# A change to a kernel

A Trainium2 kernel in Tile. Each change is traced through the code before it is run; then its result is given, and at the end why.

## The inputs

From the reference program:

~~~python
D_MODEL = 1024
BATCH = 1
SEQ = 1024
DEPTH = 2
N_MIXERS = 2
N_GLA = (DEPTH + 1) // 2
N_DIFF = DEPTH // 2
GLA_HEADS = 4
GLA_DK = D_MODEL // 2
GLA_DV = D_MODEL
GLA_HK = GLA_DK // GLA_HEADS
GLA_HV = GLA_DV // GLA_HEADS
GLA_GATE_RANK = 16
GLA_TAU = 16.0
GLA_CHUNK = 64
DIFF_HEADS = 8
DIFF_HEAD_DIM = D_MODEL // (2 * DIFF_HEADS)
Q_BLOCK = 128
D_FF = -(-8 * D_MODEL // (3 * 256)) * 256
NORM_EPS = 1e-6
SUBLN_EPS = 1e-5
kernel_name = "hybrid_gla_diffattn_swiglu"
_drawn_inputs = setup_inputs
def setup_inputs(seed: int = 0) -> dict:
    key = jax.random.key(seed)
    ks = jax.random.split(key, 20)
    D = D_MODEL
    def w(k, shape, fan_in):
        return jax.random.normal(k, shape, jnp.float32) * fan_in ** -0.5
    def gain(k, shape):
        return 1.0 + 0.02 * jax.random.normal(k, shape, jnp.float32)
    gla_in_w = 2 * GLA_DK + 2 * GLA_DV
    return {
        "x": jax.random.normal(ks[0], (BATCH, SEQ, D), jnp.float32),
        "gla_w_in": w(ks[1], (N_GLA, D, gla_in_w), D),
        "gla_w_gate_a": w(ks[2], (N_GLA, D, GLA_GATE_RANK), D),
        "gla_w_gate_b": w(ks[3], (N_GLA, GLA_GATE_RANK, GLA_DK), GLA_GATE_RANK),
        "gla_b_gate": 0.1 * jax.random.normal(ks[4], (N_GLA, GLA_DK), jnp.float32),
        "gla_norm": gain(ks[5], (N_GLA, GLA_HV)),
        "gla_w_out": w(ks[6], (N_GLA, GLA_DV, D), GLA_DV),
        "diff_w_in": w(ks[7], (N_DIFF, D, 3 * D), D),
        "diff_lam_q1": 0.1 * jax.random.normal(ks[8], (N_DIFF, DIFF_HEAD_DIM), jnp.float32),
        "diff_lam_k1": 0.1 * jax.random.normal(ks[9], (N_DIFF, DIFF_HEAD_DIM), jnp.float32),
        "diff_lam_q2": 0.1 * jax.random.normal(ks[10], (N_DIFF, DIFF_HEAD_DIM), jnp.float32),
        "diff_lam_k2": 0.1 * jax.random.normal(ks[11], (N_DIFF, DIFF_HEAD_DIM), jnp.float32),
        "diff_norm": gain(ks[12], (N_DIFF, 2 * DIFF_HEAD_DIM)),
        "diff_w_out": w(ks[13], (N_DIFF, D, D), D),
        "norm_mixer": gain(ks[14], (DEPTH, D)),
        "norm_ffn": gain(ks[15], (DEPTH, D)),
        "ffn_w_in": w(ks[16], (DEPTH, D, 2 * D_FF), D),
        "ffn_w_out": w(ks[17], (DEPTH, D_FF, D), D_FF),
        "norm_final": gain(ks[18], (D,)),
    }
def setup_inputs(seed=0):
    import zlib
    import numpy as np
    out = dict(_drawn_inputs(seed))
    spreads = {}
    factors = {'gla_norm': 3.797,
     'diff_lam_k1': 8.0,
     'diff_lam_q2': 8.0,
     'diff_norm': 6.419,
     'norm_ffn': 2.761,
     'norm_final': 2.902}
    for name, (base, spread) in spreads.items():
        noise = np.random.default_rng([zlib.crc32(name.encode()), seed]).standard_normal(out[name].shape)
        drawn = base * np.exp(spread * noise) if base else spread * noise
        out[name] = __import__('jax').numpy.asarray(drawn.astype(out[name].dtype))
    for name, factor in factors.items():
        out[name] = (out[name] * factor).astype(out[name].dtype)
    return out
~~~

## The kernel

This version passes the check below.

~~~python
import math
from contextlib import ExitStack
import concourse.bass as bass
import concourse.tile as tile
from concourse import mybir
from concourse._compat import with_exitstack
F32 = mybir.dt.float32
F32R = mybir.dt.float32r
BF16 = mybir.dt.bfloat16
U8 = mybir.dt.uint8
AF = mybir.ActivationFunctionType
ALU = mybir.AluOpType
AX = mybir.AxisListType
P = 128
S = 1024
D = 1024
KD = D // P
NH = 2
HT = S // NH
GH = 4
CPH = HT // P
DH = 8
DFT = 22
LEVELS = (64, 32, 16, 8, 4, 2, 1)
LAMBDA_INIT = 0.8 - 0.6 * math.exp(-0.3 * 1)
def merge(main, filler):
    if not main:
        return list(filler)
    out, done = [], 0
    n, k = len(main), len(filler)
    for i, f in enumerate(main):
        out.append(f)
        upto = (i + 1) * k // n
        out.extend(filler[done:upto])
        done = upto
    return out
def emit(steps):
    for f in steps:
        f()
@with_exitstack
def trunk_kernel(ctx: ExitStack, tc: tile.TileContext, xT, gin, gv, ga, gb, gout,
                 din, dv, dout, fin, fout, vecs, lamv, outT):
    nc = tc.nc
    mm = nc.tensor.matmul
    const = ctx.enter_context(tc.tile_pool(name="const", bufs=1))
    xpool = ctx.enter_context(tc.tile_pool(name="xpool", bufs=1))
    hpool = ctx.enter_context(tc.tile_pool(name="hpool", bufs=1))
    wpool = ctx.enter_context(tc.tile_pool(name="wpool", bufs=4))
    tmp = ctx.enter_context(tc.tile_pool(name="tmp", bufs=2))
    psA = ctx.enter_context(tc.tile_pool(name="psA", bufs=3, space=bass.MemoryType.PSUM))
    ident = const.tile([P, P], F32, name="ident")
    identb = const.tile([P, P], BF16, name="identb")
    ones = const.tile([P, P], F32, name="ones")
    cmask = const.tile([P, P], BF16, name="cmask")
    vec = const.tile([P, 48], F32, name="vec")
    neglam = const.tile([P, 1], F32, name="neglam")
    gdiff = const.tile([P, 1], F32, name="gdiff")
    eps6 = const.tile([P, 1], F32, name="eps6")
    eps5 = const.tile([P, 1], F32, name="eps5")
    xt = [[xpool.tile([P, HT], F32, name=f"x{k}_{s}") for s in range(NH)] for k in range(KD)]
    for s in range(NH):
        for k in range(KD):
            nc.sync.dma_start(out=xt[k][s], in_=xT[k * P:(k + 1) * P, s * HT:(s + 1) * HT])
    nc.scalar.dma_start(out=vec, in_=vecs)
    nc.vector.memset(ones, 1.0)
    nc.vector.memset(eps6, 1e-6)
    nc.vector.memset(eps5, 1e-5)
    nc.gpsimd.affine_select(out=ident, in_=ones, pattern=[[-1, P]], base=0, channel_multiplier=1,
                            compare_op=ALU.is_equal, fill=0.0)
    nc.vector.tensor_copy(out=identb, in_=ident)
    nc.vector.memset(cmask, 0.0)
    nc.gpsimd.affine_select(out=cmask, in_=cmask, pattern=[[-1, P]], base=0, channel_multiplier=1,
                            compare_op=ALU.is_ge, fill=-1e30)
    dots = const.tile([P, 2], F32, name="dots")
    def lam_consts():
        lamb = tmp.tile([P, HT], F32, name="sq", bufs=2)[:, :256].rearrange("p (a b) -> p a b", a=4)
        nc.scalar.dma_start(out=lamb, in_=lamv.partition_broadcast(P))
        pr = tmp.tile([P, HT], F32, name="sq", bufs=2)[:, :128].rearrange("p (a b) -> p a b", a=2)
        for i in range(2):
            nc.vector.tensor_tensor(out=pr[:, i, :], in0=lamb[:, 2 * i, :], in1=lamb[:, 2 * i + 1, :], op=ALU.mult)
        nc.vector.reduce_sum(out=dots, in_=pr, axis=AX.X)
        nc.scalar.activation(out=dots, in_=dots, func=AF.Exp)
        nc.vector.tensor_tensor(out=neglam, in0=dots[:, 1:2], in1=dots[:, 0:1], op=ALU.subtract)
        nc.vector.tensor_scalar(out=neglam, in0=neglam, scalar1=-LAMBDA_INIT, scalar2=None, op0=ALU.add)
        nc.vector.tensor_scalar(out=gdiff, in0=vec[:, 42:43], scalar1=1.0 - LAMBDA_INIT, scalar2=None,
                                op0=ALU.mult)
    def load_w(src, pool=None):
        raw = wpool.tile([P, 1024], F32, name="wraw", bufs=2)
        pool = pool or wpool
        hi = pool.tile([P, 1024], F32R, name="whi")
        lo = pool.tile([P, 1024], F32R, name="wlo")
        nc.sync.dma_start(out=raw, in_=src)
        nc.scalar.copy(out=hi, in_=raw)
        nc.vector.tensor_tensor(out=lo, in0=raw, in1=hi.bitcast(F32), op=ALU.subtract)
        return hi, lo
    def split(hi, lo, src):
        ins = nc.scalar.copy(out=hi, in_=src)
        nc.vector.tensor_tensor(out=lo, in0=src, in1=hi.bitcast(F32), op=ALU.subtract)
        return ins
    def mm3(ps, ahi, alo, bhi, blo, start, stop):
        mm(ps, ahi, bhi, start=start, stop=False)
        mm(ps, ahi, blo, start=False, stop=False)
        mm(ps, alo, bhi, start=False, stop=stop)
    def rstd_of(sqsum, n, eps, pspool, tag):
        ps = pspool.tile([P, HT], F32, name="ps_n", tag=tag)
        mm(ps, ones, sqsum, start=True, stop=True)
        rs = tmp.tile([P, HT], F32, name="rs", bufs=1)
        t = tmp.tile([P, HT], F32, name="sq", bufs=2)
        nc.scalar.activation(out=rs, in_=ps, func=AF.Ln, scale=1.0 / n, bias=eps6 if eps == 1e-6 else eps5)
        nc.scalar.activation(out=rs, in_=rs, func=AF.Exp, scale=-0.5)
        nc.vector.scalar_tensor_tensor(out=t, in0=ps, scalar=n * eps, in1=rs, op0=ALU.add, op1=ALU.mult)
        nc.vector.scalar_tensor_tensor(out=t, in0=t, scalar=-0.5 / n, in1=rs, op0=ALU.mult, op1=ALU.mult)
        nc.vector.scalar_tensor_tensor(out=rs, in0=t, scalar=1.5, in1=rs, op0=ALU.add, op1=ALU.mult)
        return rs
    def rms_stats(s):
        acc = tmp.tile([P, HT], F32, name="sqacc", bufs=1)
        for k in range(KD):
            if k == 0:
                nc.scalar.activation(out=acc, in_=xt[k][s], func=AF.Square)
            else:
                sq = tmp.tile([P, HT], F32, name="sq", bufs=2)
                nc.scalar.activation(out=sq, in_=xt[k][s], func=AF.Square)
                nc.vector.tensor_tensor(out=acc, in0=acc, in1=sq, op=ALU.add)
        return rstd_of(acc, D, 1e-6, psA, "psA")
    hh = [[None] * NH for _ in range(KD)]
    hl = [[None] * NH for _ in range(KD)]
    def norm_h(gcol, s):
        rs = rms_stats(s)
        for k in range(KD):
            t = tmp.tile([P, HT], F32, name="sq", bufs=2)
            nc.vector.scalar_tensor_tensor(out=t, in0=xt[k][s], scalar=vec[:, gcol + k:gcol + k + 1],
                                           in1=rs, op0=ALU.mult, op1=ALU.mult)
            hh[k][s] = hpool.tile([P, HT], F32R, name=f"hh{k}_{s}")
            hl[k][s] = hpool.tile([P, HT], F32R, name=f"hl{k}_{s}")
            split(hh[k][s], hl[k][s], t)
    def h_of(s):
        return [hh[k][s] for k in range(KD)], [hl[k][s] for k in range(KD)]
    def proj_half(w, s, ps):
        hi, lo = w
        for k in range(KD):
            mm3(ps, hi[:, k * P:(k + 1) * P], lo[:, k * P:(k + 1) * P], hh[k][s], hl[k][s],
                k == 0, k == KD - 1)
    def proj_group(items, s):
        for k in range(KD):
            for (hi, lo), ps in items:
                mm3(ps, hi[:, k * P:(k + 1) * P], lo[:, k * P:(k + 1) * P], hh[k][s], hl[k][s],
                    k == 0, k == KD - 1)
    def out_half(wts, acts, s, m, pool=None):
        ps = psA.tile([P, HT], F32, name="psA") if pool is None else pool.tile([P, HT], F32, name="psF")
        n = len(wts)
        for i, ((hi, lo), (ah, al)) in enumerate(zip(wts, acts)):
            mm3(ps, hi[:, m * P:(m + 1) * P], lo[:, m * P:(m + 1) * P], ah, al, i == 0, i == n - 1)
        nc.vector.tensor_tensor(out=xt[m][s], in0=xt[m][s], in1=ps, op=ALU.add)
    norm_h(0, 0)
    with ExitStack() as pc:
        gp = pc.enter_context(tc.tile_pool(name="gp", bufs=1))
        psB = pc.enter_context(tc.tile_pool(name="psB", bufs=5, space=bass.MemoryType.PSUM))
        spare = {"s": None, "i": 0}
        def work():
            if spare["s"] is None:
                return gp.tile([P, HT], F32, name="u", bufs=6)
            i = spare["i"] = (spare["i"] + 1) % 22
            if i >= 16:
                return gp.tile([P, HT], F32, name="u", bufs=6)
            return hpool.tile([P, HT], F32, name="u", tag=f"h{'hl'[i % 2]}{i // 2}_{spare['s']}")
        gbt = gp.tile([P, 512], F32, name="gbt")
        nc.scalar.dma_start(out=gbt, in_=gb)
        attn = [gp.tile([P, HT], F32, name=f"attn{i}") for i in range(2)]
        g1 = [gp.tile([P, HT], F32, name=f"g1_{s}") for s in range(NH)]
        umat = gp.tile([P, P], F32, name="umat")
        masks = {}
        tl = {}
        def gate1(s):
            w = load_w(ga)
            ps = psA.tile([P, HT], F32, name="psA")
            proj_half(w, s, ps)
            nc.vector.tensor_copy(out=g1[s], in_=ps)
            nc.vector.memset(g1[s][32:33, :], 1.0)
        def build_masks():
            nc.gpsimd.memset(umat, 1.0 / 16.0)
            nc.gpsimd.affine_select(out=umat, in_=umat, pattern=[[1, P]], base=0, channel_multiplier=-1,
                                    compare_op=ALU.is_ge, fill=0.0)
            for a in attn:
                nc.gpsimd.memset(a, 0.0)
            for m in LEVELS + (0,):
                n = 512 if m == 0 else 256
                mf = work()[:, :n]
                nc.gpsimd.memset(mf, 1.0)
                mk = gp.tile([P, n], U8, name=f"mask{m}")
                if m == 0:
                    nc.gpsimd.affine_select(out=mf, in_=mf, pattern=[[0, CPH], [-1, P]], base=0,
                                            channel_multiplier=1, compare_op=ALU.is_equal, fill=0.0)
                else:
                    nb = P // (2 * m)
                    nc.gpsimd.affine_select(out=mf, in_=mf, pattern=[[0, CPH], [-2 * m, nb], [0, m]], base=0,
                                            channel_multiplier=1, compare_op=ALU.is_ge, fill=0.0)
                    nc.gpsimd.affine_select(out=mf, in_=mf, pattern=[[0, CPH], [2 * m, nb], [0, m]],
                                            base=m - 1, channel_multiplier=-1, compare_op=ALU.is_ge, fill=0.0)
                nc.gpsimd.tensor_copy(out=mk, in_=mf)
                masks[m] = mk
        def qk_out(which, u, ps):
            t = gp.tile([P, HT], F32, name=which, bufs=2)
            if which == "q":
                nc.scalar.mul(t, ps, 128 ** -0.5)
            else:
                nc.scalar.copy(out=t, in_=ps)
            tl[which, u] = t
        def norm_late():
            with tc.issue_after(tl["done", GH - 2].ins):
                norm_h(0, 1)
        def qkv_steps(u):
            s, h = divmod(u, GH)
            steps = []
            def qk(which, idx):
                w = load_w(gin[idx])
                ps = psA.tile([P, HT], F32, name="psA")
                proj_half(w, s, ps)
                qk_out(which, u, ps)
            def vstep(t, c):
                if t == 0:
                    c["w"] = [load_w(gv[h, i]) for i in range(2)]
                if t % 2 == 0:
                    c["ps"] = psA.tile([P, HT], F32, name="psA")
                    tl["v", u, t // 2] = gp.tile([P, 2, 256], F32, name=f"v{t // 2}", bufs=2)
                ps = c["ps"][:, (t % 2) * 256:(t % 2 + 1) * 256]
                o = t * P
                for k in range(KD):
                    hi, lo = c["w"][k // 4]
                    j = (k % 4) * 256
                    mm3(ps, hh[k][s][:, o:o + P], hl[k][s][:, o:o + P], hi[:, j:j + 256], lo[:, j:j + 256],
                        k == 0, k == KD - 1)
                if t % 2 == 1:
                    nc.scalar.copy(out=tl["v", u, t // 2].rearrange("p a b -> p (a b)"), in_=c["ps"])
            cv = {}
            if u > 0:
                steps.append(lambda: qk("q", h))
                steps.append(lambda: qk("k", 4 + h))
            for t in range(CPH):
                steps.append(lambda t=t: vstep(t, cv))
            if u == GH:
                steps.insert(0, norm_late)
                steps.append(lambda: gate1(1))
            return steps
        def r_steps(u):
            s, h = divmod(u, GH)
            def rstep(vt):
                w = load_w(gin[8 + 2 * h + vt])
                ps = psA.tile([P, HT], F32, name="psA")
                proj_half(w, s, ps)
                t = gp.tile([P, HT], F32, name=f"sr{vt}")
                nc.scalar.copy(out=t, in_=ps)
                tl["r", u, vt] = t
            return [lambda vt=vt: rstep(vt) for vt in range(2)]
        def unit_steps(u):
            s, h = divmod(u, GH)
            c = {}
            steps = []
            at = attn[u % 2]
            def gate():
                zp = psB.tile([P, HT], F32, name="psB")
                for t in range(CPH):
                    mm(zp[:, t * P:(t + 1) * P], g1[s][:, t * P:(t + 1) * P], gbt[:, h * P:(h + 1) * P],
                       start=True, stop=True)
                e = work()
                nc.scalar.activation(out=e, in_=zp, func=AF.Abs)
                nc.scalar.activation(out=e, in_=e, func=AF.Exp, scale=-1.0)
                nc.scalar.activation(out=e, in_=e, func=AF.Ln, bias=1.0)
                gk = work()
                nc.vector.scalar_tensor_tensor(out=gk, in0=zp, scalar=0.0, in1=e, op0=ALU.min, op1=ALU.subtract)
                bp = psB.tile([P, HT], F32, name="psB")
                for t in range(CPH):
                    mm(bp[:, t * P:(t + 1) * P], gk[:, t * P:(t + 1) * P], umat, start=True, stop=True)
                c["b"] = work()
                nc.scalar.copy(out=c["b"], in_=bp)
            steps.append(gate)
            def level(m):
                q, k, b = tl["q", u], tl["k", u], c["b"]
                v4 = lambda t: t.rearrange("p (n two m) -> p n two m", two=2, m=m)
                bv, qv, kv, av = v4(b), v4(q), v4(k), v4(at)
                n = HT // (2 * m)
                mid = bv[:, :, 0, m - 1:m].broadcast_to([P, n, m])
                L = work()
                Lv = v4(L)
                ps = psB.tile([P, HT], F32, name="psB")
                nc.vector.tensor_tensor(out=Lv[:, :, 1, :], in0=bv[:, :, 1, :], in1=mid, op=ALU.subtract)
                if m > 1:
                    nc.vector.tensor_tensor(out=Lv[:, :, 0, :], in0=mid, in1=bv[:, :, 0, :], op=ALU.subtract)
                    nc.scalar.activation(out=L, in_=L, func=AF.Exp)
                    nc.vector.tensor_tensor(out=Lv[:, :, 0, :], in0=Lv[:, :, 0, :], in1=kv[:, :, 0, :], op=ALU.mult)
                    st = L
                else:
                    nc.scalar.activation(out=Lv[:, :, 1, :], in_=Lv[:, :, 1, :], func=AF.Exp)
                    st = k
                nc.vector.tensor_tensor(out=Lv[:, :, 1, :], in0=Lv[:, :, 1, :], in1=qv[:, :, 1, :], op=ALU.mult)
                nb = n // CPH
                for t in range(CPH):
                    mm(ps[:, t * 64:(t + 1) * 64].rearrange("p (n m) -> p n m", m=m),
                       st[:, t * P:(t + 1) * P], Lv[:, t * nb:(t + 1) * nb, 1, :], start=True, stop=True)
                w = lambda t: t.rearrange("p (n m) -> p n m", m=m)
                nc.vector.copy_predicated(out=av[:, :, 1, :], mask=w(masks[m]), data=w(ps[:, :256]))
            def diag():
                q, k = tl["q", u], tl["k", u]
                ps = psB.tile([P, HT], F32, name="psB")
                for t in range(CPH):
                    sl = slice(t * P, (t + 1) * P)
                    mm(ps[:, sl], k[:, sl], q[:, sl], start=True, stop=True)
                nc.vector.copy_predicated(out=at, mask=masks[0], data=ps)
            def kdec():
                k, b = tl["k", u], c["b"]
                c["n"] = CPH if s == 0 else CPH - 1
                kd = work()
                b3 = b.rearrange("p (c t) -> p c t", t=P)
                nc.vector.tensor_tensor(out=kd.rearrange("p (c t) -> p c t", t=P),
                                        in0=b3[:, :, P - 1:P].broadcast_to([P, CPH, P]), in1=b3, op=ALU.subtract)
                nc.scalar.activation(out=kd, in_=kd, func=AF.Exp)
                nc.vector.tensor_tensor(out=kd, in0=kd, in1=k, op=ALU.mult)
                tp = psB.tile([P, HT], F32, name="psB")
                for t in range(c["n"]):
                    nc.tensor.transpose(tp[:, t * P:(t + 1) * P], kd[:, t * P:(t + 1) * P], ident)
                c["kdT"] = work()
                nc.scalar.copy(out=c["kdT"][:, :c["n"] * P], in_=tp[:, :c["n"] * P])
            def qdec():
                eb = work()
                nc.scalar.activation(out=eb, in_=c["b"], func=AF.Exp)
                c["last"] = gp.tile([P, CPH], F32, name="last", bufs=2)
                nc.vector.tensor_copy(out=c["last"], in_=eb.rearrange("p (c t) -> p c t", t=P)[:, :, P - 1])
                nc.vector.tensor_tensor(out=eb, in0=eb, in1=tl["q", u], op=ALU.mult)
                c["qe"] = eb
            def state():
                kdT, last = c["kdT"], c["last"]
                for t in range(c["n"]):
                    if t % 2 == 0:
                        kv = psB.tile([P, HT], F32, name="psB")
                    cc = s * CPH + t
                    kvp = kv[:, (t % 2) * 256:(t % 2 + 1) * 256]
                    mm(kvp, kdT[:, t * P:(t + 1) * P], tl["v", u, t // 2][:, t % 2, :], start=True, stop=True)
                    if t == CPH - 1:
                        st = gp.tile([P, 256], F32, name=f"sth{h}")
                    else:
                        st = gp.tile([P, 256], F32, name="st", bufs=3)
                    if cc == 0:
                        nc.vector.tensor_copy(out=st, in_=kvp)
                    else:
                        nc.vector.scalar_tensor_tensor(out=st, in0=tl["s", h, cc], scalar=last[:, t:t + 1],
                                                       in1=kvp, op0=ALU.mult, op1=ALU.add)
                    tl["s", h, cc + 1] = st
            def outp(vt):
                ps = psB.tile([P, HT], F32, name="psB")
                vs = slice(vt * P, (vt + 1) * P)
                for t in range(CPH):
                    cc = s * CPH + t
                    sl = slice(t * P, (t + 1) * P)
                    mm(ps[:, sl], tl["v", u, t // 2][:, t % 2, vs], at[:, sl], start=True, stop=cc == 0)
                    if cc > 0:
                        mm(ps[:, sl], tl["s", h, cc][:, vs], c["qe"][:, sl], start=False, stop=True)
                o = work()
                nc.scalar.copy(out=o, in_=ps)
                c["o", vt] = o
            def norm():
                for vt in range(2):
                    nc.scalar.activation(out=tl["r", u, vt], in_=tl["r", u, vt], func=AF.Silu)
                nc.scalar.preload_act_table_set("natural_log_exp_and_others")
                acc = tmp.tile([P, HT], F32, name="sqacc", bufs=1)
                sq = tmp.tile([P, HT], F32, name="sq", bufs=2)
                nc.scalar.activation(out=acc, in_=c["o", 0], func=AF.Square)
                nc.scalar.activation(out=sq, in_=c["o", 1], func=AF.Square)
                nc.vector.tensor_tensor(out=acc, in0=acc, in1=sq, op=ALU.add)
                rs = rstd_of(acc, 256, 1e-6, psB, "psB")
                for vt in range(2):
                    o = c["o", vt]
                    nc.vector.scalar_tensor_tensor(out=o, in0=o, scalar=vec[:, 40 + vt:41 + vt],
                                                   in1=tl["r", u, vt], op0=ALU.mult, op1=ALU.mult)
                    nc.vector.tensor_tensor(out=o, in0=o, in1=rs, op=ALU.mult)
                    oh = gp.tile([P, HT], F32R, name=f"oh{vt}", bufs=1)
                    ol = gp.tile([P, HT], F32R, name=f"ol{vt}", bufs=1)
                    tl["done", u] = split(oh, ol, o)
                    tl["on", u, vt] = (oh, ol)
            steps.append(lambda: level(64))
            steps.append(kdec)
            steps.append(lambda: level(32))
            steps.append(qdec)
            steps.append(lambda: level(16))
            steps.append(state)
            for m in (8, 4, 2, 1):
                steps.append(lambda m=m: level(m))
            steps.append(diag)
            for vt in range(2):
                steps.append(lambda vt=vt: outp(vt))
            steps.append(norm)
            return steps
        def out_steps(u):
            s, h = divmod(u, GH)
            c = {}
            def one(m):
                if m == 0:
                    c["w"] = [load_w(gout[(2 * h + i) * P:(2 * h + i + 1) * P, :]) for i in range(2)]
                out_half(c["w"], [tl["on", u, vt] for vt in range(2)], s, m)
            return [lambda m=m: one(m) for m in range(KD)]
        w0 = [load_w(ga), load_w(gin[0]), load_w(gin[4])]
        pss = [psA.tile([P, HT], F32, name="psA") for _ in range(3)]
        proj_group(list(zip(w0, pss)), 0)
        nc.vector.tensor_copy(out=g1[0], in_=pss[0])
        nc.vector.memset(g1[0][32:33, :], 1.0)
        qk_out("q", 0, pss[1])
        qk_out("k", 0, pss[2])
        build_masks()
        lam_consts()
        emit(qkv_steps(0))
        NU = NH * GH
        for u in range(NU):
            fill = r_steps(u)
            if u > 0:
                fill += out_steps(u - 1)
            if u + 1 < NU:
                fill += qkv_steps(u + 1)
            spare["s"] = {0: 1, 1: 1, 2: 1, 4: 0, 5: 0, 6: 0}.get(u)
            emit(merge(unit_steps(u), fill))
            if u == NU - 2:
                with tc.issue_after(tl["done", u].ins):
                    norm_h(16, 0)
        emit(out_steps(NU - 1))
    def swiglu(layer, gcol, next_norm, first=0):
        with ExitStack() as pc:
            fp = pc.enter_context(tc.tile_pool(name=f"fp{layer}", bufs=2, reuse_waits="tile"))
            psF = pc.enter_context(tc.tile_pool(name=f"psF{layer}", bufs=5, space=bass.MemoryType.PSUM,
                                                reuse_waits="tile"))
            acts = {}
            wts = {}
            def load_in(f):
                wts[f] = (load_w(fin[layer, f]), load_w(fin[layer, DFT + f]))
            def inp(f, s):
                wg, wu = wts[f]
                pg = psA.tile([P, HT], F32, name="psA")
                proj_half(wg, s, pg)
                pu = psA.tile([P, HT], F32, name="psA")
                proj_half(wu, s, pu)
                sg = fp.tile([P, HT], F32, name="sg")
                nc.scalar.activation(out=sg, in_=pg, func=AF.Silu)
                nc.vector.tensor_tensor(out=sg, in0=sg, in1=pu, op=ALU.mult)
                ah = fp.tile([P, HT], F32R, name="ah", bufs=8)
                al = fp.tile([P, HT], F32R, name="al", bufs=8)
                split(ah, al, sg)
                acts[f, s] = (ah, al)
            def load_out(fs, pool):
                return [load_w(fout[layer, f * P:(f + 1) * P, :], pool) for f in fs]
            def outp(w, fs, s):
                for m in range(KD):
                    out_half(w, [acts[f, s] for f in fs], s, m, psF)
            load_in(0)
            load_in(1)
            inp(0, first)
            inp(1, first)
            norm_h(gcol, 1 - first)
            inp(0, 1 - first)
            inp(1, 1 - first)
            NC = DFT // 2
            for c in range(1, NC):
                for f in (2 * c, 2 * c + 1):
                    load_in(f)
                    inp(f, 0)
                    inp(f, 1)
                if c < NC - 1:
                    w = load_out((2 * c - 2, 2 * c - 1), fp)
                    outp(w, (2 * c - 2, 2 * c - 1), 0)
                    outp(w, (2 * c - 2, 2 * c - 1), 1)
            fa, fb = (2 * NC - 4, 2 * NC - 3), (2 * NC - 2, 2 * NC - 1)
            wa = load_out(fa, fp)
            wb = load_out(fb, None)
            outp(wa, fa, 0)
            outp(wb, fb, 0)
            next_norm()
            outp(wa, fa, 1)
            outp(wb, fb, 1)
    swiglu(0, 16, lambda: norm_h(8, 0))
    with ExitStack() as pc:
        ap = pc.enter_context(tc.tile_pool(name="ap", bufs=1, reuse_waits="tile"))
        psS = pc.enter_context(tc.tile_pool(name="psS", bufs=2, space=bass.MemoryType.PSUM, reuse_waits="tile"))
        psC = pc.enter_context(tc.tile_pool(name="psC", bufs=1, space=bass.MemoryType.PSUM, reuse_waits="tile"))
        ql = [[ap.tile([P, HT], F32R, name=f"ql{i}_{m}") for m in range(2)] for i in range(2)]
        for i in range(2):
            for m in range(2):
                nc.gpsimd.memset(ql[i][m][64:128, :].bitcast(F32), 0.0)
        tl = {}
        scale = 64 ** -0.5
        def dproj_steps(n):
            cq, ck, cv = {}, {}, {}
            def qstep(s):
                if "w" not in cq:
                    cq["w"] = load_w(din[n])
                ps = psA.tile([P, HT], F32, name="psA")
                proj_half(cq["w"], s, ps)
                for m in range(2):
                    src = ps[64 * m:64 * m + 64, :]
                    hi = ap.tile([P, HT], F32R, name=f"qh{m}", bufs=2)
                    nc.scalar.copy(out=hi[0:64, :], in_=src)
                    nc.scalar.copy(out=hi[64:128, :], in_=src)
                    nc.vector.tensor_tensor(out=ql[s][m][0:64, :], in0=src, in1=hi[0:64, :].bitcast(F32),
                                            op=ALU.subtract)
                    tl["q", n, s, m] = (hi, ql[s][m])
            def kstep(s):
                if "w" not in ck:
                    ck["w"] = load_w(din[DH + n])
                ps = psA.tile([P, HT], F32, name="psA")
                proj_half(ck["w"], s, ps)
                for m in range(2):
                    src = ps[64 * m:64 * m + 64, :]
                    kk = ap.tile([P, HT], F32R, name=f"kk{m}", bufs=3)
                    nc.scalar.copy(out=kk[0:64, :], in_=src)
                    nc.vector.tensor_tensor(out=kk[64:128, :], in0=src, in1=kk[0:64, :].bitcast(F32),
                                            op=ALU.subtract)
                    tl["k", n, s, m] = kk
            def vstep(t):
                if t == 0:
                    cv["w"] = [load_w(dv[n // 2, i]) for i in range(2)]
                    tl["v", n // 2] = ap.tile([P, 8, 256], F32, name="vd", bufs=1)
                if t % 2 == 0:
                    cv["ps"] = psA.tile([P, HT], F32, name="psA")
                ps = cv["ps"][:, (t % 2) * 256:(t % 2 + 1) * 256]
                s, o = t // CPH, (t % CPH) * P
                for k in range(KD):
                    hi, lo = cv["w"][k // 4]
                    j = (k % 4) * 256
                    mm3(ps, hh[k][s][:, o:o + P], hl[k][s][:, o:o + P], hi[:, j:j + 256], lo[:, j:j + 256],
                        k == 0, k == KD - 1)
                if t % 2 == 1:
                    nc.scalar.copy(out=tl["v", n // 2][:, t - 1:t + 1, :].rearrange("p a b -> p (a b)"),
                                   in_=cv["ps"])
            Q = [lambda s=s: qstep(s) for s in range(NH)]
            K = [lambda s=s: kstep(s) for s in range(NH)]
            V = [lambda t=t: vstep(t) for t in range(8)] if n % 2 == 0 else []
            return Q, K, V
        def att_steps(n, s):
            v = n % 2
            c = {}
            def scores(i):
                W = (i + 1) * P
                o = (i % CPH) * P
                sums = []
                for m in range(2):
                    qh, qlo = tl["q", n, s, m]
                    sp = psS.tile([P, S], F32, name="sp")
                    for b in range((W + HT - 1) // HT):
                        w = min(HT, W - b * HT)
                        kk = tl["k", n, b, m]
                        out = sp[:, b * HT:b * HT + w]
                        lastb = b * HT + w == W
                        mm(out, qh[:, o:o + P], kk[:, :w], start=True, stop=False)
                        mm(out, qlo[:, o:o + P], kk[:, :w], start=False, stop=not lastb)
                        if lastb:
                            mm(sp[:, W - P:W], identb, cmask, start=False, stop=True)
                    mx = ap.tile([P, 1], F32, name="mx", bufs=4)
                    nc.vector.reduce_max(out=mx, in_=sp[:, :W], axis=AX.X)
                    nc.vector.tensor_scalar(out=mx, in0=mx, scalar1=-scale, scalar2=None, op0=ALU.mult)
                    p = ap.tile([P, S], F32, name=f"p{m}", bufs=2 - m)
                    sm = ap.tile([P, 1], F32, name="sm", bufs=6)
                    nc.scalar.activation(out=p[:, :W], in_=sp[:, :W], func=AF.Exp, scale=scale, bias=mx,
                                         accum_out=sm)
                    nc.vector.reciprocal(out=sm, in_=sm)
                    if m == 1:
                        nc.vector.tensor_tensor(out=sm, in0=sm, in1=neglam, op=ALU.mult)
                    c["p", i, m] = p
                    sums.append(sm)
                p0, p1 = c["p", i, 0], c["p", i, 1]
                nc.vector.tensor_scalar(out=p0[:, :W], in0=p0[:, :W], scalar1=sums[0], scalar2=None, op0=ALU.mult)
                nc.vector.scalar_tensor_tensor(out=p0[:, :W], in0=p1[:, :W], scalar=sums[1], in1=p0[:, :W],
                                               op0=ALU.mult, op1=ALU.add)
            def values(i):
                o = (i % CPH) * P
                p0 = c["p", i, 0]
                aT = ap.tile([P, S], F32, name="aT", bufs=1)
                for b0 in range(0, i + 1, 4):
                    nb = min(4, i + 1 - b0)
                    tp = psC.tile([P, HT], F32, name="psC")
                    for j in range(nb):
                        nc.tensor.transpose(tp[:, j * P:(j + 1) * P], p0[:, (b0 + j) * P:(b0 + j + 1) * P], ident)
                    nc.scalar.copy(out=aT[:, b0 * P:(b0 + nb) * P], in_=tp[:, :nb * P])
                op = psC.tile([P, HT], F32, name="psC")
                for j in range(i + 1):
                    mm(op[:, :P], tl["v", n // 2][:, j, v * P:(v + 1) * P], aT[:, j * P:(j + 1) * P],
                       start=j == 0, stop=j == i)
                if o == 0:
                    c["o"] = tmp.tile([P, HT], F32, name="sqacc", bufs=1)
                nc.scalar.copy(out=c["o"][:, o:o + P], in_=op[:, :P])
            def dnorm():
                o = c["o"]
                sq = tmp.tile([P, HT], F32, name="sq", bufs=2)
                nc.scalar.activation(out=sq, in_=o, func=AF.Square)
                rs = rstd_of(sq, 128, 1e-5, psC, "psC")
                nc.vector.scalar_tensor_tensor(out=o, in0=o, scalar=gdiff, in1=rs, op0=ALU.mult, op1=ALU.mult)
                oh = ap.tile([P, HT], F32R, name="doh", bufs=2)
                ol = ap.tile([P, HT], F32R, name="dol", bufs=2)
                split(oh, ol, o)
                tl["on", n, s] = (oh, ol)
            i0 = s * CPH
            st = [lambda: scores(i0)]
            for i in range(i0, i0 + CPH):
                if i + 1 < i0 + CPH:
                    st.append(lambda i=i: scores(i + 1))
                st.append(lambda i=i: values(i))
            st.append(dnorm)
            return st
        def dout_steps(n, s):
            c = wout.setdefault(n, {})
            def one(m):
                if "w" not in c:
                    c["w"] = [load_w(dout[n * P:(n + 1) * P, :])]
                out_half(c["w"], [tl["on", n, s]], s, m)
            return [lambda m=m: one(m) for m in range(KD)]
        wout = {}
        nc.scalar.preload_act_table_set("natural_log_exp_and_others")
        proj = [dproj_steps(n) for n in range(DH)]
        Q, K, V = proj[0]
        emit([Q[0], K[0]] + V[:4])
        norm_h(8, 1)
        for n in range(DH - 1):
            Q, K, V = proj[n]
            dprev = dout_steps(n - 1, 1) if n > 0 else []
            if n > 0:
                emit(V[:4])
            emit(merge(att_steps(n, 0), [Q[1], K[1]] + merge(dprev, V[4:])))
            Q, K, V = proj[n + 1]
            emit(merge(att_steps(n, 1), [Q[0], K[0]] + dout_steps(n, 0)))
        n = DH - 1
        emit([K[1], Q[1]])
        emit(merge(att_steps(n, 1), dout_steps(n - 1, 1)))
        emit(dout_steps(n, 1))
        norm_h(24, 1)
        emit(att_steps(n, 0))
        emit(dout_steps(n, 0))
    def final(s):
        rs = rms_stats(s)
        for k in range(KD):
            nc.vector.scalar_tensor_tensor(out=xt[k][s], in0=xt[k][s], scalar=vec[:, 32 + k:33 + k], in1=rs,
                                           op0=ALU.mult, op1=ALU.mult)
            nc.sync.dma_start(out=outT[k * P:(k + 1) * P, s * HT:(s + 1) * HT], in_=xt[k][s])
    swiglu(1, 24, lambda: final(0), first=1)
    final(1)
def _layout(i):
    import numpy as np
    f = lambda a: np.ascontiguousarray(np.asarray(a))
    def mtiles(w):
        k, m = w.shape
        return f(w.reshape(k // P, P, m // P, P).transpose(2, 1, 0, 3).reshape(m // P, P, (k // P) * P))
    def vtiles(w):
        k, m = w.shape
        return f(w.reshape(2, 4, P, m // 256, 256).transpose(3, 0, 2, 1, 4).reshape(m // 256, 2, P, 1024))
    a = {n: np.asarray(v) for n, v in i.items()}
    gw, dw = a["gla_w_in"][0], a["diff_w_in"][0]
    out = {}
    out["xT"] = f(a["x"][0].T)
    out["gin"] = mtiles(np.concatenate([gw[:, :1024], gw[:, 2048:]], axis=1))
    out["gv"] = vtiles(gw[:, 1024:2048])
    out["ga"] = mtiles(np.pad(a["gla_w_gate_a"][0], ((0, 0), (0, 112))))[0]
    gb = np.zeros((P, 512), np.float32)
    gb[:16] = a["gla_w_gate_b"][0]
    gb[32] = a["gla_b_gate"][0]
    out["gb"] = gb
    out["gout"] = f(a["gla_w_out"][0])
    out["din"] = mtiles(dw[:, :2048])
    out["dv"] = vtiles(dw[:, 2048:])
    out["dout"] = f(a["diff_w_out"][0])
    out["fin"] = f(np.stack([mtiles(a["ffn_w_in"][l]) for l in range(2)]))
    out["fout"] = f(a["ffn_w_out"])
    col = lambda v: v.reshape(-1, P).T
    vecs = np.zeros((P, 48), np.float32)
    for j, v in enumerate((a["norm_mixer"][0], a["norm_mixer"][1], a["norm_ffn"][0], a["norm_ffn"][1],
                           a["norm_final"])):
        vecs[:, 8 * j:8 * j + 8] = col(v)
    vecs[:, 40:42] = col(a["gla_norm"][0])
    vecs[:, 42:43] = col(a["diff_norm"][0])
    out["vecs"] = vecs
    out["lamv"] = f(np.stack([a[n][0] for n in ("diff_lam_q1", "diff_lam_k1", "diff_lam_q2", "diff_lam_k2")]))
    return out
_ORDER = ["xT", "gin", "gv", "ga", "gb", "gout", "din", "dv", "dout", "fin", "fout", "vecs", "lamv"]
def kernel(**inputs):
    import numpy as np
    import concourse.bacc as _bacc
    import concourse.tile as _tile
    from concourse import mybir as _mybir
    from concourse.bass_utils import run_bass_kernel_spmd as _run
    nc = _bacc.Bacc("TRN2", target_bir_lowering=False, num_devices=1)
    lay = _layout(inputs)
    arrays, args = {}, []
    for name in _ORDER:
        a = lay[name]
        arrays[f"in_{name}"] = a
        args.append(nc.dram_tensor(f"in_{name}", a.shape, _mybir.dt.from_np(a.dtype), kind="ExternalInput").ap())
    args.append(nc.dram_tensor("out_0", (D, S), _mybir.dt.float32, kind="ExternalOutput").ap())
    with _tile.TileContext(nc) as tc:
        trunk_kernel(tc, *args)
    r = _run(nc, [arrays], core_ids=[0])
    return np.ascontiguousarray(r.results[0]["out_0"].T)[None]
~~~

## The check

Each version is built for the chip and then run in the instruction-level simulator with its race detector on. The run must end, and the outputs must be finite and agree with the reference within bounds. A version can fail by a data race, a semaphore race, a deadlock, NaN or inf, wrong values, a read of memory that it has not written, or a refusal by the build. The simulator fills memory that was never written with NaN and refuses most reads of bytes that still belong to an earlier tile. Tile gives a tile its slot at its first write; tiles of one tag take their slots in the order in which the code first writes them, while other ready work may be reordered; a deadlock over slots is found when the kernel is built.

## Change 1, to the kernel above

~~~diff
--- before.py
+++ after.py
@@ -47,7 +47,6 @@
     hpool = ctx.enter_context(tc.tile_pool(name="hpool", bufs=1))
     wpool = ctx.enter_context(tc.tile_pool(name="wpool", bufs=4))
     tmp = ctx.enter_context(tc.tile_pool(name="tmp", bufs=2))
-    psA = ctx.enter_context(tc.tile_pool(name="psA", bufs=3, space=bass.MemoryType.PSUM))
     ident = const.tile([P, P], F32, name="ident")
     identb = const.tile([P, P], BF16, name="identb")
     ones = const.tile([P, P], F32, name="ones")
@@ -101,6 +100,9 @@
         mm(ps, ahi, bhi, start=start, stop=False)
         mm(ps, ahi, blo, start=False, stop=False)
         mm(ps, alo, bhi, start=False, stop=stop)
+    gemm_ps = {}
+    def exp_ln_table():
+        return tc.keep_in_program_order(nc.scalar.preload_act_table_set("natural_log_exp_and_others"))
     def rstd_of(sqsum, n, eps, pspool, tag):
         ps = pspool.tile([P, HT], F32, name="ps_n", tag=tag)
         mm(ps, ones, sqsum, start=True, stop=True)
@@ -121,7 +123,7 @@
                 sq = tmp.tile([P, HT], F32, name="sq", bufs=2)
                 nc.scalar.activation(out=sq, in_=xt[k][s], func=AF.Square)
                 nc.vector.tensor_tensor(out=acc, in0=acc, in1=sq, op=ALU.add)
-        return rstd_of(acc, D, 1e-6, psA, "psA")
+        return rstd_of(acc, D, 1e-6, gemm_ps["pool"], "psA")
     hh = [[None] * NH for _ in range(KD)]
     hl = [[None] * NH for _ in range(KD)]
     def norm_h(gcol, s):
@@ -146,22 +148,26 @@
                 mm3(ps, hi[:, k * P:(k + 1) * P], lo[:, k * P:(k + 1) * P], hh[k][s], hl[k][s],
                     k == 0, k == KD - 1)
     def out_half(wts, acts, s, m, pool=None):
-        ps = psA.tile([P, HT], F32, name="psA") if pool is None else pool.tile([P, HT], F32, name="psF")
+        pool = pool or gemm_ps["pool"]
+        ps = pool.tile([P, HT], F32, name="psA")
         n = len(wts)
         for i, ((hi, lo), (ah, al)) in enumerate(zip(wts, acts)):
             mm3(ps, hi[:, m * P:(m + 1) * P], lo[:, m * P:(m + 1) * P], ah, al, i == 0, i == n - 1)
         nc.vector.tensor_tensor(out=xt[m][s], in0=xt[m][s], in1=ps, op=ALU.add)
-    norm_h(0, 0)
     with ExitStack() as pc:
         gp = pc.enter_context(tc.tile_pool(name="gp", bufs=1))
+        psA = pc.enter_context(tc.tile_pool(name="psA", bufs=3, space=bass.MemoryType.PSUM))
         psB = pc.enter_context(tc.tile_pool(name="psB", bufs=5, space=bass.MemoryType.PSUM))
+        gemm_ps["pool"] = psA
+        with tc.issue_after(nc.scalar.preload_act_table_set("natural_log_exp_and_others").ins):
+            norm_h(0, 0)
         spare = {"s": None, "i": 0}
         def work():
             if spare["s"] is None:
-                return gp.tile([P, HT], F32, name="u", bufs=6)
+                return gp.tile([P, HT], F32, name="u", bufs=5)
             i = spare["i"] = (spare["i"] + 1) % 22
             if i >= 16:
-                return gp.tile([P, HT], F32, name="u", bufs=6)
+                return gp.tile([P, HT], F32, name="u", bufs=5)
             return hpool.tile([P, HT], F32, name="u", tag=f"h{'hl'[i % 2]}{i // 2}_{spare['s']}")
         gbt = gp.tile([P, 512], F32, name="gbt")
         nc.scalar.dma_start(out=gbt, in_=gb)
@@ -270,11 +276,11 @@
                 bp = psB.tile([P, HT], F32, name="psB")
                 for t in range(CPH):
                     mm(bp[:, t * P:(t + 1) * P], gk[:, t * P:(t + 1) * P], umat, start=True, stop=True)
-                c["b"] = work()
-                nc.scalar.copy(out=c["b"], in_=bp)
-            steps.append(gate)
+                tl["b", u] = gp.tile([P, HT], F32, name="b", bufs=2)
+                nc.scalar.copy(out=tl["b", u], in_=bp)
+            tl["gate", u] = gate
             def level(m):
-                q, k, b = tl["q", u], tl["k", u], c["b"]
+                q, k, b = tl["q", u], tl["k", u], tl["b", u]
                 v4 = lambda t: t.rearrange("p (n two m) -> p n two m", two=2, m=m)
                 bv, qv, kv, av = v4(b), v4(q), v4(k), v4(at)
                 n = HT // (2 * m)
@@ -306,7 +312,7 @@
                     mm(ps[:, sl], k[:, sl], q[:, sl], start=True, stop=True)
                 nc.vector.copy_predicated(out=at, mask=masks[0], data=ps)
             def kdec():
-                k, b = tl["k", u], c["b"]
+                k, b = tl["k", u], tl["b", u]
                 c["n"] = CPH if s == 0 else CPH - 1
                 kd = work()
                 b3 = b.rearrange("p (c t) -> p c t", t=P)
@@ -321,7 +327,7 @@
                 nc.scalar.copy(out=c["kdT"][:, :c["n"] * P], in_=tp[:, :c["n"] * P])
             def qdec():
                 eb = work()
-                nc.scalar.activation(out=eb, in_=c["b"], func=AF.Exp)
+                nc.scalar.activation(out=eb, in_=tl["b", u], func=AF.Exp)
                 c["last"] = gp.tile([P, CPH], F32, name="last", bufs=2)
                 nc.vector.tensor_copy(out=c["last"], in_=eb.rearrange("p (c t) -> p c t", t=P)[:, :, P - 1])
                 nc.vector.tensor_tensor(out=eb, in0=eb, in1=tl["q", u], op=ALU.mult)
@@ -359,7 +365,9 @@
             def norm():
                 for vt in range(2):
                     nc.scalar.activation(out=tl["r", u, vt], in_=tl["r", u, vt], func=AF.Silu)
-                nc.scalar.preload_act_table_set("natural_log_exp_and_others")
+                with tc.issue_after(exp_ln_table().ins):
+                    norm2()
+            def norm2():
                 acc = tmp.tile([P, HT], F32, name="sqacc", bufs=1)
                 sq = tmp.tile([P, HT], F32, name="sq", bufs=2)
                 nc.scalar.activation(out=acc, in_=c["o", 0], func=AF.Square)
@@ -407,6 +415,8 @@
         lam_consts()
         emit(qkv_steps(0))
         NU = NH * GH
+        units = [unit_steps(0)]
+        tl["gate", 0]()
         for u in range(NU):
             fill = r_steps(u)
             if u > 0:
@@ -414,16 +424,23 @@
             if u + 1 < NU:
                 fill += qkv_steps(u + 1)
             spare["s"] = {0: 1, 1: 1, 2: 1, 4: 0, 5: 0, 6: 0}.get(u)
-            emit(merge(unit_steps(u), fill))
+            st = units[u]
+            if u + 1 < NU:
+                units.append(unit_steps(u + 1))
+                st = st[:7] + [tl["gate", u + 1]] + st[7:]
+            emit(merge(st, fill))
             if u == NU - 2:
                 with tc.issue_after(tl["done", u].ins):
                     norm_h(16, 0)
         emit(out_steps(NU - 1))
-    def swiglu(layer, gcol, next_norm, first=0):
+    def swiglu(layer, gcol, next_norm, first=0, post=None):
         with ExitStack() as pc:
             fp = pc.enter_context(tc.tile_pool(name=f"fp{layer}", bufs=2, reuse_waits="tile"))
             psF = pc.enter_context(tc.tile_pool(name=f"psF{layer}", bufs=5, space=bass.MemoryType.PSUM,
                                                 reuse_waits="tile"))
+            psA = pc.enter_context(tc.tile_pool(name=f"psA{layer}", bufs=3, space=bass.MemoryType.PSUM,
+                                                reuse_waits="tile"))
+            gemm_ps["pool"] = psA
             acts = {}
             wts = {}
             def load_in(f):
@@ -463,19 +480,25 @@
                     w = load_out((2 * c - 2, 2 * c - 1), fp)
                     outp(w, (2 * c - 2, 2 * c - 1), 0)
                     outp(w, (2 * c - 2, 2 * c - 1), 1)
+            pre = exp_ln_table()
             fa, fb = (2 * NC - 4, 2 * NC - 3), (2 * NC - 2, 2 * NC - 1)
             wa = load_out(fa, fp)
             wb = load_out(fb, None)
             outp(wa, fa, 0)
             outp(wb, fb, 0)
-            next_norm()
+            with tc.issue_after(pre.ins):
+                next_norm()
             outp(wa, fa, 1)
             outp(wb, fb, 1)
+            if post is not None:
+                post()
     swiglu(0, 16, lambda: norm_h(8, 0))
     with ExitStack() as pc:
         ap = pc.enter_context(tc.tile_pool(name="ap", bufs=1, reuse_waits="tile"))
         psS = pc.enter_context(tc.tile_pool(name="psS", bufs=2, space=bass.MemoryType.PSUM, reuse_waits="tile"))
         psC = pc.enter_context(tc.tile_pool(name="psC", bufs=1, space=bass.MemoryType.PSUM, reuse_waits="tile"))
+        psA = pc.enter_context(tc.tile_pool(name="psD", bufs=2, space=bass.MemoryType.PSUM, reuse_waits="tile"))
+        gemm_ps["pool"] = psA
         ql = [[ap.tile([P, HT], F32R, name=f"ql{i}_{m}") for m in range(2)] for i in range(2)]
         for i in range(2):
             for m in range(2):
@@ -574,15 +597,14 @@
                     for j in range(nb):
                         nc.tensor.transpose(tp[:, j * P:(j + 1) * P], p0[:, (b0 + j) * P:(b0 + j + 1) * P], ident)
                     nc.scalar.copy(out=aT[:, b0 * P:(b0 + nb) * P], in_=tp[:, :nb * P])
-                op = psC.tile([P, HT], F32, name="psC")
+                if o == 0:
+                    c["op"] = psC.tile([P, HT], F32, name="psO")
                 for j in range(i + 1):
-                    mm(op[:, :P], tl["v", n // 2][:, j, v * P:(v + 1) * P], aT[:, j * P:(j + 1) * P],
+                    mm(c["op"][:, o:o + P], tl["v", n // 2][:, j, v * P:(v + 1) * P], aT[:, j * P:(j + 1) * P],
                        start=j == 0, stop=j == i)
-                if o == 0:
-                    c["o"] = tmp.tile([P, HT], F32, name="sqacc", bufs=1)
-                nc.scalar.copy(out=c["o"][:, o:o + P], in_=op[:, :P])
             def dnorm():
-                o = c["o"]
+                o = tmp.tile([P, HT], F32, name="sqacc", bufs=1)
+                nc.scalar.copy(out=o, in_=c["op"])
                 sq = tmp.tile([P, HT], F32, name="sq", bufs=2)
                 nc.scalar.activation(out=sq, in_=o, func=AF.Square)
                 rs = rstd_of(sq, 128, 1e-5, psC, "psC")
@@ -607,7 +629,6 @@
                 out_half(c["w"], [tl["on", n, s]], s, m)
             return [lambda m=m: one(m) for m in range(KD)]
         wout = {}
-        nc.scalar.preload_act_table_set("natural_log_exp_and_others")
         proj = [dproj_steps(n) for n in range(DH)]
         Q, K, V = proj[0]
         emit([Q[0], K[0]] + V[:4])
@@ -633,8 +654,7 @@
             nc.vector.scalar_tensor_tensor(out=xt[k][s], in0=xt[k][s], scalar=vec[:, 32 + k:33 + k], in1=rs,
                                            op0=ALU.mult, op1=ALU.mult)
             nc.sync.dma_start(out=outT[k * P:(k + 1) * P, s * HT:(s + 1) * HT], in_=xt[k][s])
-    swiglu(1, 24, lambda: final(0), first=1)
-    final(1)
+    swiglu(1, 24, lambda: final(0), first=1, post=lambda: final(1))
 def _layout(i):
     import numpy as np
     f = lambda a: np.ascontiguousarray(np.asarray(a))
~~~

### Trace

1. Diff in order.
 - The kernel-wide `psA` pool goes. `gemm_ps` and `exp_ln_table` are added.
 - `rms_stats` and `out_half` take their pool from `gemm_ps["pool"]`. `out_half` now names its tile "psA" in whichever pool it gets.
 - Mixer phase: own `psA` (3) beside `psB` (5). `norm_h(0, 0)` moves inside, behind a table load. Tag "u" goes 6→5.
 - `c["b"]` becomes `tl["b", u]`, tag "b", 2 slots. `gate` leaves the step list and is kept in `tl["gate", u]`.
 - `norm` is split into `norm` and `norm2`.
 - Loop: unit 0's gate runs before the loop. Gate u+1 is inserted at position 7 of unit u's steps.
 - `swiglu`: own `psA{layer}` (3), a table load, `post`.
 - Attention: pool "psD" (2), tag "psO" in `psC`. `dnorm` makes "sqacc". The old preload is removed, and `final(1)` becomes `post`.

2. PSUM banks. The mixer takes 3 + 5 = 8. In `swiglu`, psF holds one tag "psA" with 5 slots and psA{layer} has 3, so 8. In attention `sp` is [128,1024] fp32, 2 banks × 2 = 4; psC has tags "psC" and "psO", 1 each, and psD has 2, so 8. Each phase fits exactly. The Trainium skill gives 8 banks of 2 KiB per partition (PSUM page).

3. Pool names. Is a stale `psA` reached? Mixer closures run before the attention block rebinds the name. `swiglu` has a local `psA`, and each phase sets `gemm_ps["pool"]` before its first `norm_h` or `out_half`. `final(1)` as `post` runs inside the second `swiglu`'s `ExitStack`, so its pool is open. Closed.

4. SBUF in the mixer, bytes per partition, small tiles counted at 32.
 - const: 512+256+512+256+192+160 = 1888. x: 32768. h: 65536. wpool: 8192+16384+16384 = 40960. tmp: 4096+2048+2048 = 8192. Subtotal 149344.
 - gp: u 10240, gbt 2048, attn 4096, g1 4096, umat 512, masks 2304, q 4096, k 4096, v 8192, sr 4096, last 64, sth 4096, st 3072, oh 4096, ol 4096, b 4096. Sum 63296.
 - Total 212640, against 224 KiB − 16 KiB = 212992. It fits by 352 bytes, before any small constants that the builder keeps, which are not printed.

5. Do five "u" slots starve? In a unit without spares, `level(16)` has kdT, qe and L live. At the inserted gate, qe, e and gk are live. At the end, qe and o0 are live, then o0 and o1. Three never exceed five, so no slot cycle follows from that.

6. "b" with 2 slots: b(u+1) is first written in the middle of unit u while b(u) is still read by the levels. b(u−1) has had its last read in unit u−1's `level(1)`. Two slots suffice.

7. "psO". Is the four-column group safe? `c["op"][:, o:o + P]` receives four groups in turn. Each opens with `start=j == 0`, which clears the bits of the bank but not the data. Groups are issued one after another on the PE, none stays open across another's start, and the only reader is `nc.scalar.copy(out=o, in_=c["op"])` in `dnorm`. The numbers survive. The next unit's first write waits for that copy to release the slot.

8. psD with 2 slots: `vstep` holds one tile across two steps, and the `out_half` tiles between them turn over in the other. No cycle.

9. Moved read: the early gate. It reads `g1[s][:, t * P:(t + 1) * P]` with `s, h = divmod(u, GH)`. Who has written `g1[s]` at each call?
 - Gate 0, before the loop: `g1[0]` was written by `nc.vector.tensor_copy(out=g1[0], in_=pss[0])`. Good.
 - Gates 1 to 3, in units 0 to 2: s = 0, the same tile. Good.
 - Gate 4, in unit 3: divmod(4, 4) = (1, 0), so it reads `g1[1]`. The only writer is `gate1(1)`, by `nc.vector.tensor_copy(out=g1[s], in_=ps)` and the memset of row 32. That call is appended at the end of `qkv_steps(4)` by `steps.append(lambda: gate1(1))`.

10. The place of that writer, by hand for u = 3.
 - Fill is `r_steps(3)` 2 + `out_steps(2)` 8 + `qkv_steps(4)`: norm_late, q, k, four v steps, gate1, which is 8. Total 18, with gate1 the 18th.
 - Main has 14 steps (level64, kdec, level32, qdec, level16, state, levels 8/4/2/1, diag, two outp, norm) plus the inserted gate, 15 in all. The gate is index 7.
 - `merge` emits `out.append(f)` before the fill for that index. Ahead of index 7, 7·18//15 = 8 fill steps have been emitted. The 18th comes only after index 14.
 - So gate 4 is traced with ten fill steps still to come, gate1(1) the last of them. Even `norm_late`, the 11th, which makes the half-1 activations that gate1 needs, has not been traced.

11. Before the change, could this occur? There the gate was the first step of unit 4 itself, traced after all of unit 3's merge and therefore after `gate1(1)`. The order held only because of that placement.

12. Can scheduling rescue it? Dependencies follow traced order: the read of `g1[1]` precedes its first write, so it gets no read-after-write edge, and the later write must come after the read. `g1[1]` has no slot at the read, since a slot is given at the first write. The matmul `mm(zp[:, ...], g1[s][:, ...], gbt[...])` therefore reads bytes nobody has written. How the builder words such a read, or whether it stalls on it, is not in the printed lines.

13. Remaining places. Gates 5 to 7 read `g1[1]` after its write. `norm2` inside `issue_after` sets `tl["done", u]` through the same `split`, so `norm_late` and `norm_h(16, 0)` find it. `pre` in `swiglu` precedes the `next_norm` that uses it. `dnorm` takes its copy of "psO" after the last `values`. Nothing further is found there.

14. Weighing. The missing write of `g1[1]` before gate 4 is certain on every schedule. The 352-byte SBUF margin is only a possible fault. The forecast is a read of memory never written, at unit 3's inserted gate. A slot deadlock at build is the nearest alternative.

Verdict before the run: it reads memory that it has not written, or goes out of bounds (chance of passing: 4 in 100).

### Result

The version deadlocked.

~~~text
DeadlockException: Deadlock detected!
Tile whi_10566 (needed by I-10569, InstTensorCopy from kernel.py::92) is waiting for a slot of tag 'whi' (without tag= or offset=, a tile's tag is its name) of pool 'wpool' (bufs=4); all of that tag's slots are held by whi_10260, whi_10328, whi_10381, whi_10560.
Tile wraw_11124 (needed by I-11127, InstDMACopy from kernel.py::91) is waiting for a slot of tag 'wraw' (without tag= or offset=, a tile's tag is its name) of pool 'wpool' (bufs=2); all of that tag's slots are held by wraw_10565, wraw_11056.
Tile psA_10697 (needed by I-10698, InstMatmult from kernel.py::100) is waiting for a slot of tag 'psA' (without tag= or offset=, a tile's tag is its name) of pool 'psD' (bufs=2); all of that tag's slots are held by psA_10572, psA_10622.
Tile aT_10857 (needed by I-10861, InstTensorCopy from kernel.py::599) is waiting for a slot of tag 'aT' (without tag= or offset=, a tile's tag is its name) of pool 'ap' (bufs=1); all of that tag's slots are held by aT_10791.
Tile psC_10925 (needed by I-10926, InstMatmult from kernel.py::598) is waiting for a slot of tag 'psC' (without tag= or offset=, a tile's tag is its name) of pool 'psC' (bufs=1); all of that tag's slots are held by psC_10858.
If the tiles on a line above must be live at the same time, raise bufs= for their tag or give some of them another tag.
  line 709, in kernel: with _tile.TileContext(nc) as tc:
~~~

## Trying a fix

In attention at n=2, `emit(V[:4])` loads `whi_10560` and `whi_10566`. Slots are held by `whi_10260` (Q), `whi_10328` (K), `whi_10381` (`dout`, head 1) and `whi_10560`, so the fifth waits. Both psD slots, `psA_10572` and `psA_10622`, belong to V steps needing `whi_10566` for k≥4. `Q[1]`, which would release `whi_10260`, needs `psA_10697`. The third psA slot formerly broke this cycle; the change's `bufs=2` removed it, contradicting step 8. The aT, psC and wraw lines follow. PSUM is full and SBUF nearly so, so the repair must retire Q and K weights before V loads: trace `Q[1]`, `K[1]` first, at every n. Steps 9 to 11's separate `g1[1]` fault also remains; gate 4 must follow `gate1(1)`.

~~~diff
--- before.py
+++ after.py
@@ -428,6 +428,9 @@
             if u + 1 < NU:
                 units.append(unit_steps(u + 1))
-                st = st[:7] + [tl["gate", u + 1]] + st[7:]
+                if u + 1 != GH:
+                    st = st[:7] + [tl["gate", u + 1]] + st[7:]
             emit(merge(st, fill))
+            if u + 1 == GH:
+                tl["gate", GH]()
             if u == NU - 2:
                 with tc.issue_after(tl["done", u].ins):
@@ -637,7 +640,6 @@
             Q, K, V = proj[n]
             dprev = dout_steps(n - 1, 1) if n > 0 else []
-            if n > 0:
-                emit(V[:4])
-            emit(merge(att_steps(n, 0), [Q[1], K[1]] + merge(dprev, V[4:])))
+            emit([Q[1], K[1]] + (V[:4] if n > 0 else []))
+            emit(merge(att_steps(n, 0), merge(dprev, V[4:])))
             Q, K, V = proj[n + 1]
             emit(merge(att_steps(n, 1), [Q[0], K[0]] + dout_steps(n, 0)))
~~~

After `Q[1]` and `K[1]`, only `dout` and the two V weights are live: three of four `whi` slots. Both projections wait only on work traced earlier: `qh` has two slots, `kk` three, and `ql[1]` was last read in the previous head. Gate 4 now follows the write of `g1[1]`, when five "u" slots and two "b" slots suffice. No space is added. The remaining risk is a fault in later code that the deadlock hid, chiefly the second `swiglu` with its `post`. Chance of passing: 85 in 100.

The patched version passed the check.

The run confirms that both edits together build and pass; neither was tested alone, and the patched version was not run on a chip. The patch cures the fault. It traces `Q[1]` and `K[1]` ahead of `att_steps(n, 0)` instead of among its steps, also at n = 0 and odd n, where no V load needs it, and it gives up gate 4's early place. The fix paragraph's "must" and "at every n" are too strong: by the slot count it would do to retire the Q weight alone, at even n from 2 on, because K, `dout` and the two V weights then fill exactly four `whi` slots. That smaller edit was not run. The message prints no n: "at n=2" is inferred from the code.

## Why change 1 failed

The rule comes from the check's text and the message: slots go out in first-write order, and a held slot blocks until its tile's last use. Five live weight pairs over four slots can therefore pass only if a later projection overtakes the waiting V steps. Before the change a free PSUM slot let it do so.

On a chip. The build stops while the instructions are being ordered, so no program exists and nothing reaches a chip.

The trace in hindsight. Step 8 went wrong. It says "`vstep` holds one tile across two steps, and the `out_half` tiles between them turn over in the other. No cycle." It assumed that one V tile is open at a time and looked at no weight slots. No step counted "whi" in attention, though `bufs=4` of `wpool`, the two loads of `vstep(0)` and the place of `emit(V[:4])` were all printed.

Steps 9 to 11 count correctly: gate 4 precedes 10 of 18 fill steps, `gate1(1)` the last. That misordered read of `g1[1]` is in the failing code. The message does not name it, so no run shows its outcome, and the patched version no longer has it. Step 14 ranked it first as certain, yet the build stopped at slots. The space sum of step 4 recounts to 212640, and the message raises no space refusal.

To carry over. When a change cuts a pool's slots, as from three to two here, or alters which tiles are live together or in what order they are first written, list the tiles in first-write order with the tiles of other tags each needs in order to finish. Then check whether every step that could free a full tag needs, directly or through other tags, a slot held by a tile that is itself waiting for that full tag. Standing later in the code is not enough for a deadlock: with three slots `Q[1]` stood behind the V steps and could still run.
